# A change to a kernel

A Trainium2 kernel in Tile for eight cores. Each change is traced through the code before it is run; then its result is given, and at the end why.

## The inputs

From the reference program:

~~~python
D_MODEL = 1024
BATCH = 1
SEQ = 512
DEPTH = 1
HEAD_DIM = 64
N_MOBA_HEADS = 6
N_SB_HEADS = 6
N_MEM_HEADS = 4
MOBA_WIDTH = N_MOBA_HEADS * HEAD_DIM
SB_WIDTH = N_SB_HEADS * HEAD_DIM
MEM_WIDTH = N_MEM_HEADS * HEAD_DIM
N_MEM = 256
MOBA_BLOCK = 256
MOBA_TOPK = 3
MOBA_QCHUNK = 64
SB_QBLOCK = 128
N_BUCKETS = 32
MAX_DISTANCE = 128
N_GROUPS = 4
EXPERTS_PER_GROUP = 8
N_EXPERTS = N_GROUPS * EXPERTS_PER_GROUP
EXPERT_TOPK = 2
D_EXPERT = 512
MOE_BLOCK = 256
N_BRANCH = 3
PROJ_WIDTH = 3 * MOBA_WIDTH + 3 * SB_WIDTH + MEM_WIDTH + N_BRANCH * D_MODEL
DEEPNORM_ALPHA = (2.0 * DEPTH) ** 0.25
DEEPNORM_BETA = (8.0 * DEPTH) ** -0.25
LN_EPS = 1e-5
NEG = -1e30
kernel_name = "hybrid_moba_stickbreak_memxattn_hiermoe_deepnorm"
_drawn_inputs = setup_float32
def setup_float32(seed: int = 0) -> dict:
    key = jax.random.key(0)
    ks = jax.random.split(key, 20)
    f32 = jnp.float32
    L, D = DEPTH, D_MODEL
    def nrm(k, shape, scale):
        return jax.random.normal(k, shape, f32) * scale
    return {
        "x": nrm(ks[0], (BATCH, SEQ, D), 1.0),
        "mem": nrm(ks[1], (BATCH, N_MEM, D), 1.0),
        "w_in": nrm(ks[2], (L, D, PROJ_WIDTH), D ** -0.5),
        "w_mem_kv": nrm(ks[3], (L, D, 2 * MEM_WIDTH), D ** -0.5),
        "rel_bias": nrm(ks[4], (N_BUCKETS, N_MOBA_HEADS), 0.5),
        "w_br_moba": nrm(ks[5], (L, MOBA_WIDTH, D), MOBA_WIDTH ** -0.5),
        "w_br_sb": nrm(ks[6], (L, SB_WIDTH, D), SB_WIDTH ** -0.5),
        "w_br_mem": nrm(ks[7], (L, MEM_WIDTH, D), MEM_WIDTH ** -0.5),
        "w_out": nrm(ks[8], (L, D, D), D ** -0.5 * DEEPNORM_BETA),
        "ln1_g": 1.0 + nrm(ks[9], (L, D), 0.02),
        "ln1_b": nrm(ks[10], (L, D), 0.02),
        "w_router_group": nrm(ks[11], (L, D, N_GROUPS), D ** -0.5),
        "b_router_group": nrm(ks[12], (L, N_GROUPS), 0.01),
        "w_router_expert": nrm(ks[13], (L, D, N_EXPERTS), D ** -0.5),
        "b_router_expert": nrm(ks[14], (L, N_EXPERTS), 0.01),
        "w_gate": nrm(ks[15], (L, N_EXPERTS, D, D_EXPERT), D ** -0.5),
        "w_up": nrm(ks[16], (L, N_EXPERTS, D, D_EXPERT), D ** -0.5),
        "w_down": nrm(ks[17], (L, N_EXPERTS, D_EXPERT, D), D_EXPERT ** -0.5 * DEEPNORM_BETA),
        "ln2_g": 1.0 + nrm(ks[18], (L, D), 0.02),
        "ln2_b": nrm(ks[19], (L, D), 0.02),
    }
def setup_float32(seed=0):
    import zlib
    import numpy as np
    out = dict(_drawn_inputs(seed))
    spreads = {}
    factors = {'b_router_group': 7.592, 'b_router_expert': 7.561, 'ln2_g': 2.913, 'ln2_b': 2.842}
    for name, (base, spread) in spreads.items():
        noise = np.random.default_rng([zlib.crc32(name.encode()), seed]).standard_normal(out[name].shape)
        drawn = base * np.exp(spread * noise) if base else spread * noise
        out[name] = __import__('jax').numpy.asarray(drawn.astype(out[name].dtype))
    for name, factor in factors.items():
        out[name] = (out[name] * factor).astype(out[name].dtype)
    return out
def setup_inputs():
    return {k: jnp.asarray(v).astype(jnp.bfloat16) for k, v in setup_float32(0).items()}
~~~

## The kernel

This version passes the check below. Parts that the changes do not touch are left out, as marked.

~~~python
import math
from contextlib import ExitStack
import numpy as np
import ml_dtypes
from concourse import mybir
import concourse.bass as bass
from concourse.libnrt import PhysicalAddress, get_dma_mask_from_physical, logical_to_physical_core_id
ds = bass.ds
BF = mybir.dt.bfloat16
F32 = mybir.dt.float32
U32 = mybir.dt.uint32
ALU = mybir.AluOpType
ACT = mybir.ActivationFunctionType
AX = mybir.AxisListType
ALPHA = 2.0 ** 0.25
EPS = 1e-5
NEG = -1e30
C = 64
GROUPS = [list(range(8))]
_DBG = None
def input_shard_spec():
    ax = ("core_a", "core_b", "hbm")
    return {
        "w_gate": (None, ax, None, None),
        "w_up": (None, ax, None, None),
        "w_down": (None, ax, None, None),
    }
def _bucket(rel):
    rel = np.maximum(rel, 0)
    relf = np.maximum(rel, 1).astype(np.float32)
    large = 16 + (np.log(relf / np.float32(16)) / np.float32(math.log(8.0)) * np.float32(16)).astype(np.int32)
    return np.where(rel < 16, rel, np.minimum(large, 31))
# ... lines 33 to 54 left out
def dump(nc, name, ap):
    if _DBG is None:
        return
    t = nc.dram_tensor("dbg_" + name, list(ap.shape), ap.dtype, kind="ExternalOutput")
    nc.sync.dma_start(out=t[tuple(slice(None) for _ in ap.shape)], in_=ap)
    _DBG.append("dbg_" + name)
def kernel(tc, ins, outs):
# ... lines 62 to 67 left out
    bias_d = nc.dram_tensor("bias_row", [384], BF)
    with tc.sbuf_pool(name="wt", bufs=1) as wp, tc.psum_pool(name="ps", bufs=7) as pp, \
            tc.psum_pool(name="wps", bufs=1) as wpp:
        es = ExitStack()
        sp = es.enter_context(tc.sbuf_pool(name="early", bufs=1))
        def ps(name):
            return pp.tile([128, 512], F32, name=name, tag="ps")
        def psb(name):
            return pp.tile([128, 1024], BF, name=name, tag="ps")
        def table(name, after):
            t = nc.scalar.preload_act_table_set(name)
            tc.add_manual_dep(t.ins, after.ins.name,
                              mybir.DependencyInfo(mybir.DependencyClass.NoSync, mybir.DependencyReason.DATA), reason="table order")
        pid = nc.sync.partition_id()
        hab = nc.sync.snap(pid % 6)
        hm = nc.sync.snap(pid % 4)
        nc.scalar.preload_act_table_set("softplus")
        dum = wp.tile([128, 512], BF, name="dum")
        nc.vector.memset(dum[:], 0.0)
        wps = wpp.tile([128, 512], F32, name="wps")
        def keep_busy(n, w=512, after=None):
            for _ in range(n):
                m = tc.keep_in_program_order(nc.tensor.matmul(wps[:, 0:w], dum[:, 0:128], dum[:, 0:w], start=True, stop=True))
                if after is not None:
                    tc.add_manual_dep(m.ins, after.ins.name,
                                      mybir.DependencyInfo(mybir.DependencyClass.Sync, mybir.DependencyReason.DATA), reason="paced")
                    after = None
        keep_busy(6)
        ca = wp.tile([128, 4, 128], BF, name="ca")
        cg = wp.tile([128, 2, 128], BF, name="cg")
        nc.gpsimd.memset(cg[:, 0, :], 1.0)
        nc.gpsimd.memset(cg[:, 1, :], -1.0)
        cav = ca_d[:, :].rearrange("p (a b) -> p a b", a=4)
        nc.sync.dma_start(out=ca[:, 0, :], in_=cav[:, 0, :])
        IDN, ANT, NT, NEGM = (ca[:, i, :] for i in range(4))
        ONE, NO = cg[:, 0, :], cg[:, 1, :]
        win = ins["w_in"][0]
        wmk = ins["w_mem_kv"][0]
        x = sp.tile([128, 4, 1024], BF, name="x", tag="x")
        xv = ins["x"][0].rearrange("(j p) d -> p j d", p=128)
        for j in range(4):
            nc.sync.dma_start(out=x[:, j, :], in_=xv[:, j, :])
        W = sp.tile([128, 8, 3, 2, 64], BF, name="W")
        WM = sp.tile([128, 8, 4, 64], BF, name="WM")
        rb = wp.tile([33, 1], BF, name="rb")
        nc.vector.memset(rb[32:33, :], NEG)
        oh = wp.tile([33, 384], BF, name="oh")
        cb = wp.tile([128, 224], BF, name="cb")
        US = cb[:, 0:128]
        IOT = cb[:, 128:192]
        IO32 = cb[0:64, 128:160]
        COLG = cb[0:64, 192:224]
        SELH = wp.tile([2, 128], BF, name="selh")[:]
        BAND = wp.tile([128, 240], BF, name="band")
        PAIR = wp.tile([128, 128], F32, name="pair")
        IDF = wp.tile([128, 128], F32, name="idf")
        EPSC = wp.tile([128, 1], F32, name="epsc")[:]
        lnr = wp.tile([2, 4, 512], BF, name="lnr")
        WRe = wp.tile([64, 2, 8, 32], BF, name="WRe")
        WRg = wp.tile([64, 2, 8, 4], BF, name="WRg")
        gb = wp.tile([64, 2, 2, 8], BF, name="gb")
        BRb = wp.tile([1, 40], BF, name="BRb")
        nc.gpsimd.memset(BRb[:], NEG)
        xo = sp.tile([64, 1024], BF, name="xo")
        xov = ins["x"][0].rearrange("(j s p) d -> j (s p) d", j=4, p=16)
        small = [(cb[:], cb_d[:, :]), (SELH, sel_d[:, :])]
        for i, nm in enumerate(("ln1_g", "ln1_b", "ln2_g", "ln2_b")):
            small.append((lnr[:, i, :], ins[nm][0].rearrange("(h d) -> h d", h=2)))
        small += [(BRb[:, 0:4], ins["b_router_group"][0:1, :]), (BRb[:, 8:40], ins["b_router_expert"][0:1, :])]
        for t, nm in ((WRg, "w_router_group"), (WRe, "w_router_expert")):
            small.append((t[:].rearrange("p h k c -> p h (k c)"), ins[nm][0].rearrange("(h p k) c -> p h (k c)", h=2, k=8)))
        for i, nm in enumerate(("ln1_g", "ln1_b")):
            small.append((gb[:, i], ins[nm][0].rearrange("(h p k) -> p h k", h=2, k=8)))
        for j in range(4):
            small.append((xo[j * 16:(j + 1) * 16, :], xov[j, ds(pid * 16, 16), :]))
        def few(n):
            for _ in range(min(n, len(small))):
                o, i = small.pop(0)
                nc.sync.dma_start(out=o, in_=i)
        def head_w(t, b):
            o = b * 1152 + t * 384
            nc.sync.dma_start(out=W[:, :, t, b, :],
                              in_=win[:, ds(hab * 64 + o, 64)].rearrange("(k p) c -> p k c", p=128))
# ... lines 151 to 159 left out
        mem = sp.tile([128, 2, 1024], BF, name="mem")
# ... lines 161 to 170 left out
        WG = sp.tile([128, 8, 384], BF, name="WG")
# ... lines 172 to 174 left out
        WBR = sp.tile([128, 8, 1024], BF, name="WBR")
        wchain = []
        wq = []
        def wdma(out, in_):
            wq.append((out, in_))
        def release(n, after=None):
            for _ in range(min(n, len(wq))):
                d = nc.sync.dma_start(out=wq[0][0], in_=wq[0][1])
                wq.pop(0)
                dep = mybir.DependencyInfo(mybir.DependencyClass.Sync, mybir.DependencyReason.DATA)
                if after is not None:
                    tc.add_manual_dep(d.ins, after.ins.name, dep, reason="weight stream stage")
                    after = None
                if wchain:
                    tc.add_manual_dep(d.ins, wchain[-1].ins.name,
                                      mybir.DependencyInfo(mybir.DependencyClass.NoSync, mybir.DependencyReason.DATA),
                                      reason="weight stream order")
                if len(wchain) >= 4:
                    tc.add_manual_dep(d.ins, wchain[-4].ins.name, dep, reason="weight stream depth")
                wchain.append(d)
# ... lines 195 to 200 left out
        WO = sp.tile([128, 8, 1024], BF, name="WO")
# ... lines 202 to 204 left out
        EW = []
        def load_expert(pool, e):
            g = pool.tile([128, 8, 512], BF, name=f"wg{e}")
            u = pool.tile([128, 8, 512], BF, name=f"wu{e}")
            d = pool.tile([128, 4, 1024], BF, name=f"wd{e}")
# ... lines 210 to 214 left out
                        f, h = q % 2, q // 2
                        wdma(t[:, 2 * f:2 * f + 2, h * 512:(h + 1) * 512], v[:, 2 * f:2 * f + 2, h * 512:(h + 1) * 512])
                else:
                    for q in range(4):
                        wdma(t[:, 2 * q:2 * q + 2, :], v[:, 2 * q:2 * q + 2, :])
            EW.append((g, u, d))
        for e in range(3):
            load_expert(wp, e)
        release(7)
        xT = sp.tile([128, 8, 512], BF, name="xT")
        for j in range(4):
            t = psb("tr")
            for k in range(8):
                nc.tensor.transpose(t[:, k * 128:(k + 1) * 128], x[:, j, k * 128:(k + 1) * 128], IDN)
            tv = t[:].rearrange("p (k t) -> p k t", k=8)
            nc.vector.tensor_copy(xT[:, 0:4, j * 128:(j + 1) * 128], tv[:, 0:4, :])
            nc.scalar.copy(xT[:, 4:8, j * 128:(j + 1) * 128], tv[:, 4:8, :])
        nc.gpsimd.memset(EPSC, EPS / ALPHA ** 2)
        nc.gpsimd.memset(BAND[:], 0.0)
        nc.gpsimd.tensor_copy(IDF[:], IDN)
        br_ps = ps("br_ps")
        nc.tensor.matmul(br_ps[0:1, 0:384], rb[:], oh[:], start=True, stop=True)
        brow = sp.tile([1, 384], BF, name="brow")
        nc.vector.tensor_copy(brow[:], br_ps[0:1, 0:384])
        H = sp.tile([128, 256], BF, name="H")
        bv = brow[:, 0:256]
        nc.scalar.dma_start(out=H[:], in_=bass.AP(bv.tensor, bv.offset, [list(bv.ap[0]), [1, 128], [1, 256]]))
        qT = sp.tile([128, 512], BF, name="qT")
        kTa = sp.tile([128, 512], BF, name="kTa")
        kTb = sp.tile([128, 512], BF, name="kTb")
        V = sp.tile([128, 4, 2, 64], BF, name="V")
        Vm = sp.tile([128, 2, 64], BF, name="Vm")
        qm = sp.tile([128, 512], BF, name="qm")
        km = sp.tile([128, 256], BF, name="km")
        nc.gpsimd.memset(kTa[64:128, :], 0.0)
        nc.gpsimd.memset(kTb[0:64, :], 0.0)
        p = ps("q")
        for k in range(8):
            nc.tensor.matmul(p[:], W[:, k, 0].rearrange("p a c -> p (a c)"), xT[:, k, :], start=(k == 0), stop=(k == 7))
        nc.vector.tensor_scalar(qT[:], p[:], 0.125, None, op0=ALU.mult)
        p = ps("k")
        for k in range(8):
            nc.tensor.matmul(p[:], W[:, k, 1].rearrange("p a c -> p (a c)"), xT[:, k, :], start=(k == 0), stop=(k == 7))
        nc.vector.tensor_copy(kTb[64:128, :], p[64:128, :])
        nc.scalar.copy(kTa[0:64, :], p[0:64, :])
        pv = ps("v")
        def vproj(j):
            for k in range(8):
                nc.tensor.matmul(pv[:, j * 128:(j + 1) * 128], xT[:, k, j * 128:(j + 1) * 128],
                                 W[:, k, 2].rearrange("p a c -> p (a c)"), start=(k == 0), stop=(k == 7))
        vproj(0)
        zps = {}
        SPm = sp.tile([128, 4, 512], BF, name="SPm")
        AP = sp.tile([128, 2, 4, 512], BF, name="AP", tag="x")
        AT, Pa = AP[:, 0], AP[:, 1]
        for kc in (3, 2, 1, 0):
# ... lines 271 to 275 left out
            zps[kc] = z
        table("exp_and_others", sp_last)
        for j in range(1, 4):
            vproj(j)
        nc.vector.tensor_copy(V[:], pv[:].rearrange("p (j a c) -> p j a c", j=4, a=2))
        def gate(b):
            p = ps("g")
            for k in range(8):
                nc.tensor.matmul(p[:], WG[:, k, b * 128:(b + 1) * 128], xT[:, k, :], start=(k == 0), stop=(k == 7))
            last = nc.scalar.activation(GT[:, :, b, :].rearrange("p s (j t) -> p j s t", j=4),
                                        p[:].rearrange("p (j s t) -> p j s t", j=4, s=8), ACT.Tanh, scale=0.5)
            return last
        GT = sp.tile([128, 8, 3, 64], BF, name="GT")
        mx = sp.tile([128, 4], F32, name="mx")
        nmx = sp.tile([128, 4], F32, name="nmx")
        rs = sp.tile([128, 4], F32, name="rs")
        def moba_scores(qc):
            w = 128 * (qc + 1)
            s = ps("s")
            nc.tensor.matmul(s[:, 0:w], qT[:, qc * 128:(qc + 1) * 128], kTa[:, 0:w], start=True, stop=False)
            k0 = max(0, qc - 1)
            for kc in range(k0, qc + 1):
                nc.tensor.matmul(s[:, kc * 128:(kc + 1) * 128], H[:, (qc - kc) * 128:(qc - kc + 1) * 128], ANT,
                                 start=False, stop=(kc == qc))
            nc.vector.reduce_max(mx[:, qc:qc + 1], s[:, 0:w], axis=AX.X)
            nc.vector.tensor_scalar(nmx[:, qc:qc + 1], mx[:, qc:qc + 1], -1.0, None, op0=ALU.mult)
            nc.scalar.activation(Pa[:, qc, 0:w], s[:, 0:w], ACT.Exp, bias=nmx[:, qc:qc + 1], accum_out=rs[:, qc:qc + 1])
        def sb_sum(kc):
            w = 512 - 128 * kc
            z = zps[kc]
            for k2 in range(3, kc, -1):
                nc.tensor.matmul(z[:, (k2 - kc) * 128:w], NO, SPm[:, k2, 0:512 - 128 * k2], start=False, stop=False, skip_group_check=True)
            nc.tensor.matmul(z[:, 0:w], NT, SPm[:, kc, 0:w], start=False, stop=True, skip_group_check=True)
            nc.scalar.activation(AT[:, kc, 0:w], z[:, 0:w], ACT.Exp)
        moba_scores(3)
        sb_sum(3)
# ... lines 312 to 317 left out
        mT = sp.tile([128, 8, 256], BF, name="mT")
        for j in range(2):
# ... lines 320 to 323 left out
            nc.vector.tensor_copy(mT[:, :, j * 128:(j + 1) * 128], tv)
        nc.gpsimd.tensor_copy(WM[:, :, 2, :], WM[:, :, 1, :])
        p = ps("qm_ps")
        for k in range(4):
            for g in range(2):
                nc.tensor.matmul(p[g * 64:(g + 1) * 64, :], WM[:, g * 4 + k, 0, :], xT[:, g * 4 + k, :],
                                 start=(k == 0), stop=(k == 3))
        nc.vector.tensor_scalar(qm[:], p[:], 0.125, None, op0=ALU.mult)
        p = ps("km_ps")
        for k in range(8):
# ... lines 334 to 341 left out
        Yn = sp.tile([128, 4, 192], BF, name="Yn")
# ... lines 343 to 348 left out
        mm = sp.tile([128, 4], F32, name="mm")
        nmm = sp.tile([128, 4], F32, name="nmm")
        ms = sp.tile([128, 4], F32, name="ms")
        Pm = sp.tile([128, 4, 256], BF, name="Pm")
        for h2 in range(2):
# ... lines 354 to 357 left out
            nc.vector.reduce_max(mm[:, h2 * 2:h2 * 2 + 2], s[:].rearrange("p (a b) -> p a b", a=2), axis=AX.X)
            nc.vector.tensor_scalar(nmm[:, h2 * 2:h2 * 2 + 2], mm[:, h2 * 2:h2 * 2 + 2], -1.0, None, op0=ALU.mult)
            for q2 in range(2):
                qc = h2 * 2 + q2
                nc.scalar.activation(Pm[:, qc, :], s[:, q2 * 256:(q2 + 1) * 256], ACT.Exp, bias=nmm[:, qc:qc + 1],
                                     accum_out=ms[:, qc:qc + 1])
        PTa = sp.tile([128, 4, 512], BF, name="PTa")
# ... lines 365 to 383 left out
        ra = sp.tile([128, 4], F32, name="ra")
        nc.vector.reciprocal(ra[:], rs[:])
        nc.vector.tensor_tensor(Yn[:, :, 0:64], ya[:, 0:256].rearrange("p (j c) -> p j c", j=4),
                                ra[:].unsqueeze(2).to_broadcast([128, 4, 64]), op=ALU.mult)
        PTm = sp.tile([128, 4, 2, 128], BF, name="PTm")
        t = psb("ptm")
# ... lines 390 to 399 left out
        rm = sp.tile([128, 4], F32, name="rm")
        nc.vector.reciprocal(rm[:], ms[:])
        nc.vector.tensor_tensor(Yn[:, :, 128:192], ym[:, 0:256].rearrange("p (j c) -> p j c", j=4),
                                rm[:].unsqueeze(2).to_broadcast([128, 4, 64]), op=ALU.mult)
        dump(nc, "Yn", Yn[:])
        Gr = sp.tile([128, 8, 3, 64], BF, name="Gr")
        Yr = sp.tile([64, 3, 8, 64], BF, name="Yr")
        with tc.collective(replica_groups=GROUPS, shared_outs=[Gr[:], Yr[:]], sems=4) as cc:
            for t3 in (1, 0, 2):
                cc.remote_dma_broadcast_einops(Yr[:, t3], Yn[:, :, t3 * 64:(t3 + 1) * 64], remote_sem=cc.sems[0],
                                               rearrange="R (S p) j c -> S (j p) R c")
            for b in range(3):
                if b == 2:
                    last_tanh = gate(b)
                cc.remote_dma_broadcast_einops(Gr[:, :, b, :], GT[:, :, b, :],
                                               remote_sem=cc.sems[1 + b], rearrange="R p S c -> S p R c")
            cc.wait_inc(cc.sems[0], 48, acquire=[Yr[:]])
            for b in range(3):
                cc.wait_inc(cc.sems[1 + b], 16, acquire=[Gr[:, :, b, :]])
        release(16, last_tanh)
        table("natural_log_exp_and_others", last_tanh)
        dump(nc, "Yr", Yr[:])
        dump(nc, "Gr", Gr[:])
        keep_busy(5)
        t = psb("ytp")
        for i in range(3):
            nc.tensor.transpose(t[:, i * 64:(i + 1) * 64], Yr[:, 0, 2 * i:2 * i + 2, :].rearrange("p a c -> p (a c)"), IDN[0:64, 0:64])
            nc.tensor.transpose(t[:, (3 + i) * 64:(4 + i) * 64], Yr[:, 1, 2 * i:2 * i + 2, :].rearrange("p a c -> p (a c)"), IDN[0:64, 0:64])
        for i in range(2):
            nc.tensor.transpose(t[:, (6 + i) * 64:(7 + i) * 64], Yr[:, 2, 2 * i:2 * i + 2, :].rearrange("p a c -> p (a c)"), IDN[0:64, 0:64])
        keep_busy(1)
        yT = sp.tile([128, 8, 64], BF, name="yT")
        nc.vector.tensor_scalar(yT[:], t[:, 0:512].rearrange("p (i t) -> p i t", i=8), 0.5 / ALPHA, None, op0=ALU.mult)
        mg = sp.tile([128, 8, 64], BF, name="mg")
        Gv = Gr[:].rearrange("p r b t -> p (r b) t")
        tm = []
        for b, (i0, i1) in enumerate(((0, 3), (3, 6), (6, 8))):
            p = ps("brp")
            for c in range(8):
                for i in range(i0, i1):
                    nc.tensor.matmul(p[:, c * 64:(c + 1) * 64], WBR[:, i, c * 128:(c + 1) * 128], yT[:, i, :],
                                     start=(i == i0), stop=(i == i1 - 1))
            tb = sp.tile([128, 8, 64], BF, name=f"tb{b}")
            pv = p[:].rearrange("p (c t) -> p c t", c=8)
            if b < 2:
                nc.vector.scalar_tensor_tensor(tb[:], Gv[:, b * 8:b * 8 + 8], 1.0, pv, op0=ALU.add, op1=ALU.mult)
                tm.append(tb)
                if b == 1:
                    nc.vector.tensor_tensor(tm[0][:], tm[0][:], tm[1][:], op=ALU.add)
            else:
                for q in range(2):
                    c4 = slice(q * 4, q * 4 + 4)
                    nc.vector.scalar_tensor_tensor(tb[:, c4], Gv[:, b * 8 + q * 4:b * 8 + q * 4 + 4], 1.0, pv[:, c4], op0=ALU.add, op1=ALU.mult)
                    nc.vector.tensor_tensor(mg[:, c4], tm[0][:, c4], tb[:, c4], op=ALU.add)
        bsum = wp.tile([128, 16], F32, name="bsum")
        nc.vector.reduce_sum(bsum[:], IDF[:].rearrange("p (b c) -> p c b", b=8), axis=AX.X)
        nc.vector.tensor_copy(BAND[:, 112:128], bsum[:])
        nc.gpsimd.tensor_tensor(PAIR[:, 0:64], IDF[:, 0:64], IDF[:, 64:128], op=ALU.add)
        nc.gpsimd.tensor_scalar(PAIR[:, 64:128], PAIR[:, 0:64], 1.0 / 1024, None, op0=ALU.mult)
        nc.gpsimd.tensor_copy(PAIR[:, 0:64], PAIR[:, 64:128])
        LN = wp.tile([128, 4, 512], BF, name="LN")
        def ln_rows(i):
            p = ps("lnp")
            nc.tensor.matmul(p[:], SELH, lnr[:, i, :], start=True, stop=True)
            nc.scalar.copy(LN[:, i, :], p[:])
        ln_rows(0)
        ln_rows(1)
        WRb = sp.tile([64, 16, 40], BF, name="WRb")
        nc.gpsimd.memset(WRb[:], 0.0)
        nc.gpsimd.tensor_copy(WRb[:, :, 0:4], WRg[:].rearrange("p h k c -> p (h k) c"))
        nc.gpsimd.tensor_copy(WRb[:, :, 8:40], WRe[:].rearrange("p h k c -> p (h k) c"))
        WRx = wp.tile([64, 16, 40], F32, name="WRx")
        gcb = sp.tile([64, 2, 16, 64], BF, name="gcb")
        gbv = gb[:].rearrange("p i h k -> p i (h k)")
        nc.gpsimd.tensor_tensor(WRx[:], WRb[:], gbv[:, 0].unsqueeze(2).to_broadcast([64, 16, 40]), op=ALU.mult)
        for i in range(2):
            nc.gpsimd.tensor_copy(gcb[:, i], gbv[:, i].unsqueeze(2).to_broadcast([64, 16, 64]))
        p = ps("s12")
        nc.tensor.matmul(p[0:64, 40:80], ONE[0:1, 0:64], BRb[:], start=True, stop=False)
        for k in range(16):
            nc.tensor.matmul(p[0:64, 40:80], gcb[:, 1, k, :], WRb[:, k, :], start=False, stop=(k == 15))
        for k in range(16):
            nc.tensor.matmul(p[0:64, 0:40], gcb[:, 0, k, :], WRb[:, k, :], start=(k == 0), stop=(k == 15))
        S12 = wp.tile([64, 80], F32, name="S12")
        nc.scalar.copy(S12[:], p[0:64, 0:80])
        def ln_begin(src_ps, src_sb):
            m2 = wp.tile([128, 2], F32, name="m2", bufs=2)
            nc.vector.reduce_sum(m2[:, 0:1], src_sb, axis=AX.X)
            sq = wp.tile([128, 512], BF, name="sq")
            nc.scalar.activation(sq[:], src_ps, ACT.Square, accum_out=m2[:, 1:2])
            return m2
        def ln_sums(src_ps, m2):
            tc.keep_in_program_order(nc.tensor.matmul(sps[:, 0:2], PAIR[:], m2[:], start=True, stop=True))
        def ln_finish(sps):
            mo = wp.tile([128, 4], F32, name="mo", bufs=2)
            nc.vector.tensor_copy(mo[:, 0:1], sps[:, 0:1])
            nc.vector.scalar_tensor_tensor(mo[:, 2:3], mo[:, 0:1], mo[:, 0:1], sps[:, 1:2], op0=ALU.mult, op1=ALU.subtract)
            nc.scalar.activation(mo[:, 2:3], mo[:, 2:3], ACT.Ln, scale=-1.0, bias=EPSC)
            nc.scalar.activation(mo[:, 3:4], mo[:, 2:3], ACT.Exp, scale=-0.5)
            return mo
        mix = ps("mix")
        for h in range(2):
            nc.tensor.matmul(mix[h * 64:(h + 1) * 64, :], IDN[0:64, 0:64], xo[:, h * 512:(h + 1) * 512], start=True, stop=False,
                             skip_group_check=True)
        for c in range(8):
            for h in range(2):
                nc.tensor.matmul(mix[h * 64:(h + 1) * 64, :], mg[:, c, :], WO[:, c, h * 512:(h + 1) * 512],
                                 start=False, stop=(c == 7), skip_group_check=True)
        sps = ps("sps")
        mxs = wp.tile([128, 512], F32, name="mxs")
        nc.vector.tensor_copy(mxs[:], mix[:])
        msum = ln_begin(mix[:], mxs[:])
        rp = [ps("rp0"), ps("rp1")]
        for k in range(8):
            nc.tensor.transpose(rp[k // 4][0:64, (k % 4) * 128:(k % 4 + 1) * 128], mxs[:, k:512:8], IDF[:])
        ln_sums(mix[:], msum)
        es.close()
        es = ExitStack()
        sp = es.enter_context(tc.sbuf_pool(name="late", bufs=1, reuse_waits="tile"))
        load_expert(sp, 3)
        def ln_apply(src_ps, mo, gi, out, pin=False):
            xr = sp.tile([128, 512], F32, name="xr", bufs=2)
            nc.vector.scalar_tensor_tensor(xr[:], src_ps, mo[:, 0:1], LN[:, gi, :], op0=ALU.subtract, op1=ALU.mult)
            a = nc.vector.scalar_tensor_tensor(out, xr[:], mo[:, 3:4], LN[:, gi + 1, :], op0=ALU.mult, op1=ALU.add)
            if pin:
                tc.keep_in_program_order(a)
            return xr
        rT = sp.tile([64, 8, 128], F32, name="rT")
# ... lines 528 to 536 left out
        x1b = sp.tile([128, 512], BF, name="x1b")
        x1l = sp.tile([128, 512], BF, name="x1l")
        mo = ln_finish(sps)
        xr = ln_apply(mix[:], mo, 0, x1b[:], pin=True)
        x1 = sp.tile([128, 512], F32, name="x1")
        L = sp.tile([64, 40], F32, name="L")
        tc.keep_in_program_order(nc.vector.scalar_tensor_tensor(L[:], S12[:, 0:40], mo[0:64, 0:1], lg[0:64, 0:40], op0=ALU.mult, op1=ALU.subtract))
        nc.vector.tensor_scalar(ed0 := sp.tile([64, 1], F32, name="nr")[:], mo[0:64, 3:4], -1.0, None, op0=ALU.mult)
        nc.vector.scalar_tensor_tensor(L[:], L[:], ed0, S12[:, 40:80], op0=ALU.mult, op1=ALU.add)
        dump(nc, "L", L[:])
        g8 = sp.tile([64, 8], F32, name="g8")
        gi8 = sp.tile([64, 8], U32, name="gi8")
        ev = nc.vector.max(g8[:], L[:, 0:8])
        keep_busy(2, after=ev)
        nc.vector.max_index(gi8[:], g8[:], L[:, 0:8])
        gf = sp.tile([64, 1], F32, name="gf")
        nc.vector.tensor_copy(gf[:], gi8[:, 0:1])
        gd = sp.tile([64, 4], F32, name="gd")
        nc.vector.tensor_scalar(gd[:], L[:, 0:4], g8[:, 0:1], None, op0=ALU.subtract)
        ge = sp.tile([64, 4], F32, name="ge")
        gs = sp.tile([64, 1], F32, name="gs")
        nc.scalar.activation(ge[:], gd[:], ACT.Exp, accum_out=gs[:])
        Lm = sp.tile([64, 32], F32, name="Lm")
        nc.vector.tensor_scalar(Lm[:], COLG, gf[:], NEG, op0=ALU.not_equal, op1=ALU.mult)
        release(100, nc.vector.tensor_tensor(Lm[:], Lm[:], L[:, 8:40], op=ALU.add))
        e8 = sp.tile([64, 8], F32, name="e8")
        ei8 = sp.tile([64, 8], U32, name="ei8")
        ev = nc.vector.max(e8[:], Lm[:])
        keep_busy(2, after=ev)
        nc.vector.max_index(ei8[:], e8[:], Lm[:])
        ef = sp.tile([64, 2], F32, name="ef")
        nc.vector.tensor_copy(ef[:], ei8[:, 0:2])
        ed = sp.tile([64, 4], F32, name="ed")
        nc.vector.tensor_tensor(ed[:, 0:1], e8[:, 1:2], e8[:, 0:1], op=ALU.subtract)
        last_exp = nc.scalar.activation(ed[:, 1:2], ed[:, 0:1], ACT.Exp)
        nc.vector.scalar_tensor_tensor(ed[:, 2:3], ed[:, 1:2], 1.0, gs[:], op0=ALU.add, op1=ALU.mult)
        wts = sp.tile([64, 2], F32, name="wts")
        nc.vector.reciprocal(wts[:, 0:1], ed[:, 2:3])
        nc.vector.tensor_tensor(wts[:, 1:2], wts[:, 0:1], ed[:, 1:2], op=ALU.mult)
        Gd = sp.tile([64, 32], F32, name="Gd")
        G2 = sp.tile([64, 32], F32, name="G2")
        nc.vector.tensor_scalar(Gd[:], IO32, ef[:, 0:1], wts[:, 0:1], op0=ALU.is_equal, op1=ALU.mult)
        nc.vector.tensor_scalar(G2[:], IO32, ef[:, 1:2], wts[:, 1:2], op0=ALU.is_equal, op1=ALU.mult)
        gdi = nc.vector.tensor_tensor(Gd[:], Gd[:], G2[:], op=ALU.add)
        keep_busy(8, after=gdi)
        G4 = sp.tile([128, 4, 4], F32, name="G4")
        Mk = sp.tile([128, 5, 4], BF, name="Mk")
        nc.gpsimd.memset(Mk[:, 4], 0.0)
        thr = sp.tile([1, 512 // C - 1], F32, name="thr")
        for i in range(512 // C - 1):
            nc.gpsimd.memset(thr[:, i:i + 1], float(C * (i + 1)))
        X1r = sp.tile([128, 4, 2, 512], BF, name="X1r")
        with tc.collective(replica_groups=GROUPS, shared_outs=[G4[:], X1r[:]], sems=2) as cc:
            sem, sem2 = cc.sems
            for h in range(2):
                cc.remote_dma_broadcast_einops(X1r[:, :, h, :], x1b[h * 64:(h + 1) * 64, :], remote_sem=sem,
                                               repeat="R (j p) f -> S (R p) j f", sizes={"j": 4})
            cc.remote_dma_broadcast_einops(G4[:], Gd[:], remote_sem=sem2, rearrange="R (j p) (S e) -> S (R p) j e",
                                           sizes={"j": 4, "e": 4})
            cc.wait_inc(sem2, 16, acquire=[G4[:]])
            cc.wait_inc(sem, 32, acquire=[X1r[:]])
        dump(nc, "Gd", Gd[:])
        dump(nc, "G4", G4[:])
        dump(nc, "X1r", X1r[:])
        table("silu_and_others", last_exp)
        nc.vector.tensor_scalar(Mk[:, 0:4], G4[:], 0.0, None, op0=ALU.is_gt)
        ps0 = sp.tile([128, 4, 4], F32, name="ps0")
        nc.vector.tensor_scalar(ps0[:], Mk[:, 0:4], -1e6, 1e6, op0=ALU.mult, op1=ALU.add)
        pos = ps("pos")
        nc.tensor.matmul(pos[:, 0:20], US, Mk[:].rearrange("p j e -> p (j e)"), start=True, stop=False, skip_group_check=True)
# ... lines 607 to 610 left out
        ps4 = sp.tile([128, 4, 4], F32, name="ps4")
        nc.vector.tensor_tensor(ps4[:], ps0[:], pos[:, 0:16].rearrange("p (j e) -> p j e", j=4), op=ALU.add)
        G4b = sp.tile([128, 4, 4], BF, name="G4b")
        nc.vector.tensor_copy(G4b[:], G4[:])
        P = sp.tile([128, 4, 4, C], BF, name="P")
        for e in range(4):
            lastP = nc.vector.tensor_tensor(P[:, :, e, :], IOT.unsqueeze(1).to_broadcast([128, 4, C]),
                                    ps4[:, :, e].unsqueeze(2).to_broadcast([128, 4, C]), op=ALU.is_equal)
        x1i = nc.vector.scalar_tensor_tensor(x1[:], xr[:], mo[:, 3:4], LN[:, 1, :], op0=ALU.mult, op1=ALU.add)
        nc.gpsimd.tensor_tensor(x1l[:], x1[:], x1b[:], op=ALU.subtract)
        tc.add_manual_dep(x1i.ins, lastP.ins.name, mybir.DependencyInfo(mybir.DependencyClass.NoSync, mybir.DependencyReason.DATA),
                          reason="after dispatch")
        cm = sp.tile([1, 1], F32, name="cm")
        nc.vector.reduce_max(cm[:], pos[0:1, 16:20], axis=AX.X)
        past = sp.tile([1, 512 // C - 1], F32, name="past")
        nc.vector.tensor_scalar(past[:], thr[:], cm[:], None, op0=ALU.is_lt)
        nrf = sp.tile([1, 1], F32, name="nrf")
        nc.vector.reduce_sum(nrf[:], past[:], axis=AX.X)
        nri = sp.tile([1, 1], mybir.dt.int32, name="nri")
        nc.vector.tensor_copy(nri[:], nrf[:])
        XG = sp.tile([128, 2, 8, 128], BF, name="XG")
        PT = sp.tile([128, 2, 4, 128], BF, name="PT")
        gsl = sp.tile([128, 2], F32, name="gsl")
        Ys = sp.tile([128, 2, 1024], BF, name="Ys")
        def dispatch(P):
            for pr in range(2):
                for q2 in range(2):
                    p = ps("xg")
                    for c4 in range(4):
                        for j in range(4):
                            nc.tensor.matmul(p[:, c4 * 128:(c4 + 1) * 128], X1r[:, j, q2, c4 * 128:(c4 + 1) * 128],
                                             P[:, j, 2 * pr:2 * pr + 2, :].rearrange("p e c -> p (e c)"), start=(j == 0), stop=(j == 3))
                    pv = p[:].rearrange("p (c s) -> p c s", c=4)
                    if q2 == 0:
                        nc.vector.tensor_copy(XG[:, pr, 0:4, :], pv)
                    else:
                        nc.scalar.copy(XG[:, pr, 4:8, :], pv)
                gp = ps("gp")
                for j in range(4):
                    nc.tensor.matmul(gp[:, 0:2], P[:, j, 2 * pr:2 * pr + 2, :].rearrange("p e c -> p (e c)"),
                                     G4b[:, j, 2 * pr:2 * pr + 2], start=(j == 0), stop=(j == 3))
                nc.vector.tensor_scalar(gsl[0:64, pr:pr + 1], gp[0:64, 0:1], 1.0 / ALPHA, None, op0=ALU.mult)
                nc.vector.tensor_scalar(gsl[64:128, pr:pr + 1], gp[64:128, 1:2], 1.0 / ALPHA, None, op0=ALU.mult)
                t = psb("ptp")
                for j in range(4):
                    nc.tensor.transpose(t[:, j * 128:(j + 1) * 128], P[:, j, 2 * pr:2 * pr + 2, :].rearrange("p e c -> p (e c)"), IDN)
                nc.vector.tensor_copy(PT[:, pr], t[:, 0:512].rearrange("p (j t) -> p j t", j=4))
        dispatch(P)
        Part = sp.tile([128, 4, 1024], BF, name="Part")
        Rr = sp.tile([128, 4, 1024], BF, name="Rr")
        def gate_up(e, extra=None):
            pw = [ps("pg"), ps("pu")]
            paced = e >= 2 and extra is None
            if paced:
                for w in range(2):
                    nc.tensor.matmul(pw[w][:, 0:256], dum[:, 0:128], dum[:, 0:256], start=True, stop=False, skip_group_check=True)
            for w in range(2):
                p = pw[w]
                for i in range(32):
                        k, f = (i // 4, i % 4) if paced else (i % 8, i // 8)
                        o = f * 64
                        nc.tensor.matmul(p[:, o:o + 64], EW[e][w][:, k, f * 128:(f + 1) * 128],
                                         XG[:, e // 2, k, (e % 2) * 64:(e % 2) * 64 + 64],
                                         start=(k == 0 and not paced), stop=(k == 7), skip_group_check=True)
            sg = sp.tile([128, 256], F32, name="sg", bufs=2)
            a = nc.scalar.activation(sg[:], pw[0][:, 0:256], ACT.Silu)
            hh = sp.tile([128, 4, 64], BF, name="hh" if extra is None else "hhx", bufs=4)
            nc.vector.tensor_tensor(hh[:].rearrange("p f c -> p (f c)"), sg[:], pw[1][:, 0:256], op=ALU.mult)
            return hh, a
        def down(e, hh, py, h):
            r = (e % 2) * 64
            for f in range(4):
                nc.tensor.matmul(py[r:r + 64, :], hh[:, f, :], EW[e][2][:, f, h * 512:(h + 1) * 512],
                                 start=(f == 0), stop=(f == 3), skip_group_check=True)
        def scale(pr, py, h):
            o = h * 512
            nc.scalar.activation(Ys[:, pr, o:o + 512], py[:], ACT.Copy, scale=gsl[:, pr:pr + 1])
        def back(pr, j, h, p):
            nc.tensor.matmul(p[:], PT[:, pr, j, :], Ys[:, pr, h * 512:(h + 1) * 512], start=(pr == 0), stop=(pr == 1),
                             skip_group_check=True)
        def overflow(nr):
            PartX = sp.tile([128, 4, 1024], BF, name="PartX")
            nc.gpsimd.memset(PartX[:], 0.0)
            psr = sp.tile([128, 4, 4], F32, name="psr")
            nc.vector.tensor_copy(psr[:], ps4[:])
            PX = sp.tile([128, 4, 4, C], BF, name="PX")
            with tc.For_i(0, nr):
                nc.vector.tensor_scalar(psr[:], psr[:], -float(C), None, op0=ALU.add)
                for e in range(4):
                    nc.vector.tensor_tensor(PX[:, :, e, :], IOT.unsqueeze(1).to_broadcast([128, 4, C]),
                                            psr[:, :, e].unsqueeze(2).to_broadcast([128, 4, C]), op=ALU.is_equal)
                dispatch(PX)
                for pr in range(2):
                    hx = [gate_up(2 * pr + i, True)[0] for i in range(2)]
                    for h in range(2):
                        py = ps("py")
                        for i in range(2):
                            down(2 * pr + i, hx[i], py, h)
                        scale(pr, py, h)
                for j in range(4):
                    for h in range(2):
                        a = ps("accx")
                        for pr in range(2):
                            back(pr, j, h, a)
                        o = PartX[:, j, h * 512:(h + 1) * 512]
                        nc.vector.tensor_tensor(o, a[:], o, op=ALU.add)
            return PartX
        def first(again=None):
            h0, _ = gate_up(0, again)
            h1, _ = gate_up(1, again)
            for h in range(2):
                py = ps("py")
                for e, hh in ((0, h0), (1, h1)):
                    down(e, hh, py, h)
                scale(0, py, h)
            h2, _ = gate_up(2, again)
            return h2
        h2 = first()
        y2 = sp.tile([128, 2, 256], BF, name="y2")
        def combine(cc, h2, PartX):
            acc = [ps("acc") for j in range(4)]
            for j in range(4):
                back(0, j, 0, acc[j])
            pys = [ps("py0"), wps]
            for h in range(2):
                down(2, h2, pys[h], h)
            h3, last_silu = gate_up(3)
            table("natural_log_exp_and_others", last_silu)
            for h in range(2):
                down(3, h3, pys[h], h)
                scale(1, pys[h], h)
                for j in range(4):
                    back(1, j, h, acc[j])
                    o = Part[:, j, h * 512:(h + 1) * 512]
                    if PartX is not None:
                        nc.vector.tensor_tensor(o, acc[j][:], PartX[:, j, h * 512:(h + 1) * 512], op=ALU.add)
                    elif j % 2 == 0:
                        nc.vector.tensor_copy(o, acc[j][:])
                    else:
                        nc.scalar.copy(o, acc[j][:])
                    if j % 2:
                        cc.remote_dma_broadcast_einops(Rr[:, j - 1:j + 1, h * 512:(h + 1) * 512],
                                                       Part[:, j - 1:j + 1, h * 512:(h + 1) * 512],
                                                       remote_sem=cc.sems[h * 2 + j // 2], rearrange="R (S p) j d -> S (R p) j d")
                if h == 0:
                    acc = [ps("acc") for j in range(4)]
                    for j in range(4):
                        back(0, j, 1, acc[j])
            for h in range(2):
                for q in range(2):
                    cc.wait_inc(cc.sems[h * 2 + q], 16, acquire=[Rr[:, 2 * q:2 * q + 2, h * 512:(h + 1) * 512]])
            zf = [ps("zf0"), ps("zf1")]
            for c in range(2):
                cs = slice(c * 256, c * 256 + 256)
                nc.tensor.matmul(zf[c][:, 0:256], IDN, x1b[:, cs], start=True, stop=False)
                nc.tensor.matmul(zf[c][:, 0:256], IDN, x1l[:, cs], start=False, stop=False)
            for h in range(2):
                for j in range(4):
                    o = 112 - (h * 64 + j * 16)
                    for c in range(2):
                        nc.tensor.matmul(zf[c][:, 0:256], BAND[:, o:o + 128], Rr[:, j, h * 512 + c * 256:h * 512 + c * 256 + 256],
                                         start=False, stop=(j == 3 and h == 1))
            m4 = sp.tile([128, 2, 2], F32, name="m4")
            sq2 = sp.tile([128, 256], BF, name="sq2")
            for c in range(2):
                nc.vector.reduce_sum(m4[:, c, 0:1], zf[c][:, 0:256], axis=AX.X)
                nc.scalar.activation(sq2[:], zf[1 - c][:, 0:256], ACT.Square, accum_out=m4[:, 1 - c, 1:2])
            sps = ps("sps")
            for c in range(2):
                nc.tensor.matmul(sps[:, 0:2], PAIR[:], m4[:, c, :], start=(c == 0), stop=(c == 1))
            mo2 = ln_finish(sps)
            xr2 = sp.tile([128, 2, 256], F32, name="xr2")
            for c in range(2):
                nc.vector.scalar_tensor_tensor(xr2[:, c], zf[c][:, 0:256], mo2[:, 0:1], LN[:, 2, c * 256:c * 256 + 256],
                                               op0=ALU.subtract, op1=ALU.mult)
            for c in range(2):
                nc.vector.scalar_tensor_tensor(y2[:, c], xr2[:, c], mo2[:, 3:4], LN[:, 3, c * 256:c * 256 + 256],
                                               op0=ALU.mult, op1=ALU.add)
        nr = nc.values_load(nri[0:1, 0:1], engines=mybir.ALL_ENGINES, min_val=0, max_val=512 // C - 1)
        with tc.collective(replica_groups=GROUPS, shared_outs=[Rr[:]], sems=4) as cc:
            with tc.If(nr > 0, preferred_fallthrough_block=False) as cmp:
                PartX = overflow(nr)
                dispatch(P)
                combine(cc, first(True), PartX)
            with cmp.Else():
                combine(cc, h2, None)
        F = X1r[:].rearrange("p j h d -> p (j h d)").rearrange("p (c j h d) -> p c j h d", c=2, j=4, h=2)
        with tc.collective(replica_groups=GROUPS, shared_outs=[F], sems=2) as cc:
            for arm in tc.SwitchCoreId([mybir.EngineType.Pool], n=128):
                r = arm.logical % 8
                base = arm.logical - r
                dst = PhysicalAddress.from_phys(logical_to_physical_core_id(base, arm.node_id_4), node_id=arm.node_id_4)
                mask = get_dma_mask_from_physical(arm.pa.phys, dst.phys)
                for c in range(2):
                    cc.remote_dma_fused([bass.RemoteDMATransfer(
                        dma_engine_mask=mask,
                        pieces=[([y2[h * 64 + j * 16:h * 64 + j * 16 + 16, c, :]],
                                 [bass.Dst(F[r * 16:r * 16 + 16, c, j, h, :], rid=dst.rid, pnc=dst.pnc, write_sem=cc.sems[c].sem)])
                                for j in range(4) for h in range(2)])])
                if r == 0:
# ... lines 811 to 814 left out
                    for c in range(2):
                        cc.wait_inc(cc.sems[c], total, acquire=[F[:, c]])
        ov = outs[0][0].rearrange("(j p) (h c d) -> p c j h d", p=128, h=2, c=2)
        for c in range(2):
# ... lines 819 to 823 left out
~~~

## The check

Each version is built for the chip and then run in the instruction-level simulator with its race detector on. The run must end, and the outputs must be finite and agree with the reference within bounds. A version can fail by a data race, a semaphore race, a deadlock, NaN or inf, wrong values, a read of memory that it has not written, or a refusal by the build. The simulator fills memory that was never written with NaN and refuses most reads of bytes that still belong to an earlier tile. Tile gives a tile its slot at its first write; tiles of one tag take their slots in the order in which the code first writes them, while other ready work may be reordered; a deadlock over slots is found when the kernel is built.

## Change 1, to the kernel above

~~~diff
--- before.py
+++ after.py
@@ -121,7 +121,6 @@
         BAND = wp.tile([128, 240], BF, name="band")
         PAIR = wp.tile([128, 128], F32, name="pair")
         IDF = wp.tile([128, 128], F32, name="idf")
-        EPSC = wp.tile([128, 1], F32, name="epsc")[:]
         lnr = wp.tile([2, 4, 512], BF, name="lnr")
         WRe = wp.tile([64, 2, 8, 32], BF, name="WRe")
         WRg = wp.tile([64, 2, 8, 4], BF, name="WRg")
@@ -229,7 +228,6 @@
             tv = t[:].rearrange("p (k t) -> p k t", k=8)
             nc.vector.tensor_copy(xT[:, 0:4, j * 128:(j + 1) * 128], tv[:, 0:4, :])
             nc.scalar.copy(xT[:, 4:8, j * 128:(j + 1) * 128], tv[:, 4:8, :])
-        nc.gpsimd.memset(EPSC, EPS / ALPHA ** 2)
         nc.gpsimd.memset(BAND[:], 0.0)
         nc.gpsimd.tensor_copy(IDF[:], IDN)
         br_ps = ps("br_ps")
@@ -417,7 +415,6 @@
             for b in range(3):
                 cc.wait_inc(cc.sems[1 + b], 16, acquire=[Gr[:, :, b, :]])
         release(16, last_tanh)
-        table("natural_log_exp_and_others", last_tanh)
         dump(nc, "Yr", Yr[:])
         dump(nc, "Gr", Gr[:])
         keep_busy(5)
@@ -442,15 +439,16 @@
             tb = sp.tile([128, 8, 64], BF, name=f"tb{b}")
             pv = p[:].rearrange("p (c t) -> p c t", c=8)
             if b < 2:
-                nc.vector.scalar_tensor_tensor(tb[:], Gv[:, b * 8:b * 8 + 8], 1.0, pv, op0=ALU.add, op1=ALU.mult)
+                tc.keep_in_program_order(nc.vector.scalar_tensor_tensor(tb[:], Gv[:, b * 8:b * 8 + 8], 1.0, pv, op0=ALU.add, op1=ALU.mult))
                 tm.append(tb)
                 if b == 1:
-                    nc.vector.tensor_tensor(tm[0][:], tm[0][:], tm[1][:], op=ALU.add)
+                    tc.keep_in_program_order(nc.vector.tensor_tensor(tm[0][:], tm[0][:], tm[1][:], op=ALU.add))
             else:
                 for q in range(2):
                     c4 = slice(q * 4, q * 4 + 4)
-                    nc.vector.scalar_tensor_tensor(tb[:, c4], Gv[:, b * 8 + q * 4:b * 8 + q * 4 + 4], 1.0, pv[:, c4], op0=ALU.add, op1=ALU.mult)
-                    nc.vector.tensor_tensor(mg[:, c4], tm[0][:, c4], tb[:, c4], op=ALU.add)
+                    tc.keep_in_program_order(nc.vector.scalar_tensor_tensor(
+                        tb[:, c4], Gv[:, b * 8 + q * 4:b * 8 + q * 4 + 4], 1.0, pv[:, c4], op0=ALU.add, op1=ALU.mult))
+                    tc.keep_in_program_order(nc.vector.tensor_tensor(mg[:, c4], tm[0][:, c4], tb[:, c4], op=ALU.add))
         bsum = wp.tile([128, 16], F32, name="bsum")
         nc.vector.reduce_sum(bsum[:], IDF[:].rearrange("p (b c) -> p c b", b=8), axis=AX.X)
         nc.vector.tensor_copy(BAND[:, 112:128], bsum[:])
@@ -494,8 +492,8 @@
             mo = wp.tile([128, 4], F32, name="mo", bufs=2)
             nc.vector.tensor_copy(mo[:, 0:1], sps[:, 0:1])
             nc.vector.scalar_tensor_tensor(mo[:, 2:3], mo[:, 0:1], mo[:, 0:1], sps[:, 1:2], op0=ALU.mult, op1=ALU.subtract)
-            nc.scalar.activation(mo[:, 2:3], mo[:, 2:3], ACT.Ln, scale=-1.0, bias=EPSC)
-            nc.scalar.activation(mo[:, 3:4], mo[:, 2:3], ACT.Exp, scale=-0.5)
+            nc.gpsimd.tensor_scalar(mo[:, 2:3], mo[:, 2:3], -1.0, EPS / ALPHA ** 2, op0=ALU.mult, op1=ALU.add)
+            nc.gpsimd.tensor_scalar(mo[:, 3:4], mo[:, 2:3], -0.5, None, op0=ALU.pow)
             return mo
         mix = ps("mix")
         for h in range(2):
@@ -727,15 +725,17 @@
             return h2
         h2 = first()
         y2 = sp.tile([128, 2, 256], BF, name="y2")
+        warm = sp.tile([128, 8], BF, name="warm")
         def combine(cc, h2, PartX):
+            cc.remote_dma_broadcast_einops(warm[:], dum[:, 0:8], remote_sem=cc.sems[4], rearrange="R p S -> S p R")
+            cc.wait_inc(cc.sems[4], 16, acquire=[warm[:]])
             acc = [ps("acc") for j in range(4)]
             for j in range(4):
                 back(0, j, 0, acc[j])
             pys = [ps("py0"), wps]
             for h in range(2):
                 down(2, h2, pys[h], h)
-            h3, last_silu = gate_up(3)
-            table("natural_log_exp_and_others", last_silu)
+            h3, _ = gate_up(3)
             for h in range(2):
                 down(3, h3, pys[h], h)
                 scale(1, pys[h], h)
@@ -787,7 +787,7 @@
                 nc.vector.scalar_tensor_tensor(y2[:, c], xr2[:, c], mo2[:, 3:4], LN[:, 3, c * 256:c * 256 + 256],
                                                op0=ALU.mult, op1=ALU.add)
         nr = nc.values_load(nri[0:1, 0:1], engines=mybir.ALL_ENGINES, min_val=0, max_val=512 // C - 1)
-        with tc.collective(replica_groups=GROUPS, shared_outs=[Rr[:]], sems=4) as cc:
+        with tc.collective(replica_groups=GROUPS, shared_outs=[Rr[:], warm[:]], sems=5) as cc:
             with tc.If(nr > 0, preferred_fallthrough_block=False) as cmp:
                 PartX = overflow(nr)
                 dispatch(P)
~~~

### Trace

1. Diff in order.
- The `EPSC` tile (wp, [128,1] F32) and its Pool memset go.
- `table("natural_log_exp_and_others", last_tanh)` goes.
- The vector merges of `tb`, `tm` and `mg` gain `tc.keep_in_program_order`.
- In `ln_finish`, the ScalarE Ln and Exp become two `nc.gpsimd.tensor_scalar` on `mo[:, 2:3]` and `mo[:, 3:4]`.
- New `warm` ([128,8] BF, late pool). `combine` starts with a broadcast from `dum[:, 0:8]` and a wait of 16 on `cc.sems[4]`.
- The second natural-log preload and the name `last_silu` go.
- The last-but-one collective gets `warm[:]` in `shared_outs` and `sems=5`.

2. `EPSC`: does a reader remain? Its printed reader was `bias=EPSC` in the Ln line, replaced by the immediate `EPS / ALPHA ** 2`. The ranges left out between the hunks cannot be searched; in the printed lines no use is left. Likewise `last_silu` was read only by the removed `table(...)`. `last_tanh` is still read by `release(16, last_tanh)`, `last_exp` by the silu preload.

3. Arithmetic of `ln_finish`. `sps[:,0:1]` is the mean and `sps[:,1:2]` the mean square, since `PAIR` carries 1/1024. The vector op gives mean*mean - meansq = -var. Old: exp(-0.5*ln(var + eps')). New: (-var)*(-1) + eps' = var + eps', then `pow` with -0.5. Same value. Is the base negative anywhere? The mean square is of about 1024 elements of a residual with spread near 1; the variance is far above rounding error. For the first norm the squares come from fp32 `mix`, with sums through fp32 `PAIR`. For the second norm `zf` gives them. No NaN follows.

4. Engine legality. GpSimd cannot touch PSUM, by the Trainium skill's PSUM page. Do the new ops? `mo` is `wp.tile`, SBUF; the reads of `sps` stay on VectorE (`tensor_copy`, `scalar_tensor_tensor`). Both Pool ops have fp32 [128,1] operands and immediates. The kernel already runs Pool `tensor_scalar` with mult. Whether `ALU.pow` is accepted on Pool the Trainium skill does not say; this remains a small residual doubt.

5. Order through `mo`. VectorE writes column 2, Pool rewrites it in place, Pool reads it and writes column 3, VectorE reads column 3 in `ln_apply`. The warning about consecutive Pool instructions concerns partitions of a different core; here each partition reads its own, hence the same Q7 core. Tile also tracks the read-after-write and inserts the semaphores. Columns 0 and 2 and 3 are all written before reads. `mo` has `bufs=2`, with two calls in any executed path; the `combine` trace happens twice, giving three tiles. The third may reuse the first slot; that tile's readers (`x1i`, `ln_apply`, the `L` op, `ed0`) precede the If in program order, as before the change. Closed.

6. Tables. After the first collective the active set is `exp_and_others`, preloaded after softplus. The following functions are Square, copy, then Exp for `ge` and `ed`. Exp is the anchor of that set, and tanh is in it too. Then `silu_and_others`, after which only Silu, Copy, and Square in `combine`. Is Square in that set? The skill lists only sample fillers, but says a pass of the back end loads a table before each activation that needs one; a missing preload costs time. No Ln remains in the printed code.

7. Kept order on VectorE. The trips: b=0 writes `tb0`; b=1 writes `tb1`, then adds into `tm[0]`; b=2 runs q=0 (tb2, mg 0:4), q=1 (tb2, mg 4:8). Each edge runs forward in program order, as do the data edges. Could it close a cycle with slots of tag `ps` (7)? During the merge there are `t` from `ytp` and three `brp`; each `brp` is released after its vector reader, and those readers are earlier than `lnp`, `s12`, `mix`. Around the first norm the printed lines have `mix`, `sps`, `rp0`, `rp1` live, four, plus `lg` by its later read: at most five of seven. Of the later kept instructions, `ln_sums` comes after the writes of `mix`, `rp0` and `rp1`, and the pinned `ln_apply` and `L` after all of these. If order spans engines, the earlier kept items are `keep_busy` matmuls into `wps`, whose program position is also earlier. No backward edge appears.

8. `warm` shape. In `Gr`, the input is `p S c` and the output `p R c` under "R p S c -> S p R c". Dropping c: input `dum[:, 0:8]` [128,8] as p S, output `warm` [128,8] as p R. S=8, R=8, p=128; every axis matches. `dum` is zeroed by `nc.vector.memset(dum[:], 0.0)` over 512 columns and never rewritten, so the source is initialised and free of write races.

9. Semaphore 4. `sems=5` gives indices 0 to 4; `Part` uses `h * 2 + j // 2`, that is 0,0+1,2,3. Index 4 is private to warm. The count: for `Gr` one broadcast per core is met by 16, for `Yr` three by 48. One warm broadcast therefore gives 16, equal to the wait. No early fill by another stream.

10. Branch divergence. `nr` differs by core. Could one core issue no warm? `combine` is called once in each arm, so every core sends exactly once. A core in `overflow` delays peers in their wait, but `overflow`, `dispatch(P)` and `first(True)` contain no remote wait, so it arrives. Within `combine` the send is written before the wait and the wait needs only such sends, which need no `Part`. Could the wait be scheduled before its own send? Both belong to the same collective and `warm` is a shared output whose acquire follows; the earlier collectives rely on sends standing before waits too. New is that `Part` sends follow a wait; peers' warm sends do not depend on those, so no cross-core cycle.

11. Memory of `warm`. It lies in the late pool over former early tiles. A peer's write could land on old data; membership in `shared_outs=[Rr[:], warm[:]]` gives it the readiness handshake that `Rr` has. Remote writers hit distinct columns R. The pieces are 2 bytes, and the DMA page warns that below 512 B the SDMA does read-modify-write; neighbouring columns could suffer on a chip, but nothing reads `warm` and every sender brings zeros from `dum`. `warm` fits its own padded slot, 16 bytes against the removed 4-byte `EPSC`; growth is small.

12. Pool queue. The final `ln_finish` Pool ops follow waits for `Rr`, on which their inputs depend anyway. In the first norm, Pool ops precede the sends of `x1b` and `Gd`, which need `mo`. Any earlier Pool wait, for `Yr` and `Gr`, is needed by `mix` already. No new loop.

13. Weighing: no certain fault found. The riskiest new access is the remote write into `warm`, closed by `shared_outs=[Rr[:], warm[:]], sems=5` and the matching wait of 16. Residual doubts are acceptance of `pow` on Pool and of a 2-byte remote piece. The forecast is a pass.

Verdict before the run: it passes the check (chance of passing: 84 in 100).

### Result

The version was refused by the build.

~~~text
AssertionError: tensor_scalar on nc.gpsimd: op0=pow and op1=bypass must each be one of bypass, add, subtract, mult, max, min, is_equal, is_gt, is_ge, is_le, is_lt, the Pool engine's TENSOR_SCALAR op set (neuron-cc: NCC_IXCG966 "Instruction engine check failed (Pool)"; a bit-vector op pair is a Vector-engine-only form there, NCC_IBIR766). not_equal and the bit-vector ops run on nc.vector.tensor_scalar; divide, pow, mod and abs_max on neither engine's tensor_scalar
~~~

## Trying a fix

The message refuses `op0=pow`, `op1=bypass` in a `tensor_scalar` on `nc.gpsimd`. Only the second new line of `ln_finish` has that pair: `mo[:, 3:4], mo[:, 2:3], -0.5, None, op0=ALU.pow`. Step 4 left this open as a doubt. The line before it uses `mult` and `add`, both listed; no other printed Pool `tensor_scalar` leaves the list. VectorE is no way out, since the message denies `pow` to both engines' `tensor_scalar`. This repair supplies v to the power -0.5, for v = var + eps', without `pow` or the dropped Ln. Newton's step y*(1.5 - 0.5*v*y*y) needs only `mult` and `add`. Its start 2/(1+v) comes from VectorE's `reciprocal` and never exceeds the root. Column 1 of `mo` has no printed use and serves as scratch.

~~~diff
--- before.py
+++ after.py
@@ -494,5 +494,11 @@
             nc.vector.scalar_tensor_tensor(mo[:, 2:3], mo[:, 0:1], mo[:, 0:1], sps[:, 1:2], op0=ALU.mult, op1=ALU.subtract)
             nc.gpsimd.tensor_scalar(mo[:, 2:3], mo[:, 2:3], -1.0, EPS / ALPHA ** 2, op0=ALU.mult, op1=ALU.add)
-            nc.gpsimd.tensor_scalar(mo[:, 3:4], mo[:, 2:3], -0.5, None, op0=ALU.pow)
+            nc.gpsimd.tensor_scalar(mo[:, 1:2], mo[:, 2:3], 0.5, 0.5, op0=ALU.mult, op1=ALU.add)
+            nc.vector.reciprocal(mo[:, 3:4], mo[:, 1:2])
+            for _ in range(5):
+                nc.gpsimd.tensor_tensor(mo[:, 1:2], mo[:, 3:4], mo[:, 3:4], op=ALU.mult)
+                nc.gpsimd.tensor_tensor(mo[:, 1:2], mo[:, 1:2], mo[:, 2:3], op=ALU.mult)
+                nc.gpsimd.tensor_scalar(mo[:, 1:2], mo[:, 1:2], -0.5, 1.5, op0=ALU.mult, op1=ALU.add)
+                nc.gpsimd.tensor_tensor(mo[:, 3:4], mo[:, 3:4], mo[:, 1:2], op=ALU.mult)
             return mo
         mix = ps("mix")
~~~

Every Pool operation left is `mult` or `add` on fp32 columns in SBUF, so the refusal goes. For v = 10 or 0.1 the start is 0.575 of the root, and five steps bring the error below one part in a million; v near 1 converges sooner. Each partition stays on one core. The build stopped before `warm` was tested: its 2-byte remote pieces and fifth semaphore are the main remaining risk. Chance of passing: 77 in 100.

The patched version passed the check.

The run confirms that the `mult`/`add` form builds and meets the bounds; the patched version was not run on a chip. The patch cures the fault for the check and keeps the Ln table out. It gives up the two-instruction chain: in place of its second instruction come one Pool `tensor_scalar`, a VectorE reciprocal and five dependent steps of four Pool instructions each. VectorE could hold the loop too. "Every Pool operation left" holds inside `ln_finish` alone: `x1l` uses `ALU.subtract`.

## Why change 1 failed

An engine's instruction accepts an ALU op only from the set of that engine and that instruction form; the build's own message gives the set. The assertion speaks only of the engine, the instruction form and its two ops, so values, semaphores and slots play no part. Before the change, ScalarE activations did this work, and no Pool set applied to them.

On a chip. The build refuses this version, so no program exists and nothing reaches a chip.

The trace in hindsight. Step 4 met the right line and left it open as "a small residual doubt". It took memory, dtype and immediates as legality enough, and leaned on an existing Pool `tensor_scalar` with mult, which says nothing about another op. No line printed in the kernel before the change uses pow at all, so the operator was new on its engine and in its instruction form. That deserved far more weight than a chance of 84 left it.

Step 10 is also false where it speaks of peers delayed "in their wait" and of `Part` sends that "follow a wait". `cc.wait_inc` by default only declares the count and holds no engine, and nothing reads `warm`. Step 12 makes the same mistake if its "earlier Pool wait, for `Yr` and `Gr`" means those declarations: they hold no engine themselves, and the later readers of `Yr` and `Gr` wait for the counts. Its conclusion, that no new loop arises, still holds. The count of 16 in step 9 stands. Step 13's second doubt, the 2-byte pieces, is unchanged in the patched version, which passes; its effect on a chip is not run.

To carry over. When a change moves arithmetic to another engine, check each ALU op against the set allowed for that exact engine and instruction form: on Pool, pow is refused in `tensor_scalar`, while mult and add are accepted. An operator with no precedent in the printed code is a leading risk until a rule covers it.
